# A change to a kernel

A Trainium2 kernel in Tile. Each change is traced through the code before it is run; then its result is given, and at the end why.

## The inputs

From the reference program:

~~~python
D_MODEL = 1024
BATCH = 1
SEQ = 512
DEPTH = 2
CHUNK = 64
N_MIXERS = 2
N_LAYERS_A = (DEPTH + 1) // 2
N_LAYERS_B = DEPTH // 2
A_HEADS = 8
A_HEAD_DIM = 64
A_V_DIM = 2 * A_HEAD_DIM
Q_BLOCK = 128
T5_BUCKETS = 32
T5_MAX_DIST = 1024
B_HEADS = 16
B_HEAD_DIM = D_MODEL // B_HEADS
LEFT_CHUNKS = 8
BAND = (LEFT_CHUNKS + 1) * CHUNK
MAX_REL = 256
N_EXPERTS = 16
N_GROUPS = 4
E_PER_GROUP = N_EXPERTS // N_GROUPS
TOPK_GROUPS = 1
TOP_K = 2
D_FF_EXPERT = 512
NORM_EPS = 1e-6
NEG_INF = -1e30
kernel_name = "hybrid_diffattn_chunkattn_grouped_moe"
_drawn_inputs = setup_inputs
def setup_inputs(seed: int = 0) -> dict:
    key = jax.random.key(seed)
    ks = jax.random.split(key, 24)
    D, F, E = D_MODEL, D_FF_EXPERT, N_EXPERTS
    nrm = lambda k, shape, s: jax.random.normal(k, shape, jnp.float32) * s
    gain = lambda k, shape: 1.0 + 0.02 * jax.random.normal(k, shape, jnp.float32)
    return {
        "x": nrm(ks[0], (BATCH, SEQ, D), 1.0),
        "c": nrm(ks[1], (BATCH, D), 1.0),
        "ada_w": nrm(ks[2], (DEPTH, D, 6 * D), 0.5 * D ** -0.5),
        "ada_b": nrm(ks[3], (DEPTH, 6 * D), 0.01),
        "norm_mix_g": gain(ks[4], (DEPTH, D)),
        "norm_ffn_g": gain(ks[5], (DEPTH, D)),
        "t5_bias": nrm(ks[6], (T5_BUCKETS, A_HEADS), 0.2),
        "a_w_qkv": nrm(ks[7], (N_LAYERS_A, D, 3 * D), D ** -0.5),
        "a_q_gain": gain(ks[8], (N_LAYERS_A, A_HEAD_DIM)),
        "a_k_gain": gain(ks[9], (N_LAYERS_A, A_HEAD_DIM)),
        "a_lambda": nrm(ks[10], (N_LAYERS_A, 4, A_HEAD_DIM), 0.1),
        "a_subln_g": gain(ks[11], (N_LAYERS_A, A_V_DIM)),
        "a_w_o": nrm(ks[12], (N_LAYERS_A, D, D), D ** -0.5),
        "b_w_qkv": nrm(ks[13], (N_LAYERS_B, D, 3 * D), D ** -0.5),
        "b_q_gain": gain(ks[14], (N_LAYERS_B, B_HEAD_DIM)),
        "b_k_gain": gain(ks[15], (N_LAYERS_B, B_HEAD_DIM)),
        "b_rel_bias": nrm(ks[16], (N_LAYERS_B, B_HEADS, 2 * MAX_REL + 1), 0.2),
        "b_w_o": nrm(ks[17], (N_LAYERS_B, D, D), D ** -0.5),
        "router_w": nrm(ks[18], (D, E), D ** -0.5),
        "router_bias": nrm(ks[19], (E,), 0.01),
        "moe_w_gate": nrm(ks[20], (DEPTH, E, D, F), D ** -0.5),
        "moe_w_up": nrm(ks[21], (DEPTH, E, D, F), D ** -0.5),
        "moe_w_down": nrm(ks[22], (DEPTH, E, F, D), F ** -0.5),
    }
def setup_inputs(seed=0):
    import zlib
    import numpy as np
    out = dict(_drawn_inputs(seed))
    spreads = {}
    factors = {'norm_mix_g': 4.612,
     'a_q_gain': 7.605,
     'a_k_gain': 5.93,
     'a_subln_g': 3.519,
     'b_q_gain': 8.0,
     'b_k_gain': 8.0,
     'b_rel_bias': 4.97}
    for name, (base, spread) in spreads.items():
        noise = np.random.default_rng([zlib.crc32(name.encode()), seed]).standard_normal(out[name].shape)
        drawn = base * np.exp(spread * noise) if base else spread * noise
        out[name] = __import__('jax').numpy.asarray(drawn.astype(out[name].dtype))
    for name, factor in factors.items():
        out[name] = (out[name] * factor).astype(out[name].dtype)
    return out
~~~

## The kernel

This version passes the check below. Parts that the changes do not touch are left out, as marked.

~~~python
import math
from contextlib import ExitStack
from itertools import islice
import numpy as np
import concourse.bass as bass
import concourse.tile as tile
from concourse import mybir
from concourse._compat import with_exitstack
F32 = mybir.dt.float32
F32R = mybir.dt.float32r
BF = mybir.dt.bfloat16
F16 = mybir.dt.float16
# ... lines 13 to 18 left out
D = 1024
S = 512
NT = S // 128
# ... lines 22 to 31 left out
class Ring:
    def __init__(self, nc, pool, tag, bufs):
        self.nc, self.pool, self.tag, self.bufs = nc, pool, tag, bufs
        self.todo, self.ready, self.live = [], [], []
# ... lines 36 to 38 left out
    def pump(self):
        while len(self.live) < self.bufs and self.todo:
# ... lines 41 to 45 left out
            self.todo.pop(0)
# ... lines 47 to 52 left out
    def take(self):
        return self.ready.pop(0)
    def done(self, t):
# ... lines 56 to 58 left out
        while self.live and self.live[0][1]:
            self.live.pop(0)
        self.pump()
def run_streams(streams):
    live = [[g, float(tot), 0.0] for g, tot in streams]
    while live:
# ... lines 65 to 78 left out
):
    nc = tc.nc
    V, A, P, G = nc.vector, nc.scalar, nc.tensor, nc.gpsimd
# ... lines 82 to 85 left out
    ringp = ctx.enter_context(tc.tile_pool(name="ring", bufs=1))
# ... lines 87 to 97 left out
    def bg_step(n=1, q=None):
        for _ in range(n):
            v = q if q is not None else fin_bg or bg
            if v:
                v.pop(0)()
# ... lines 103 to 117 left out
    def rsqrt_g(n, src, scale, eps):
# ... lines 119 to 123 left out
        for _ in range(3):
# ... lines 125 to 153 left out
    A.activation(cth, ccol, AF.Exp, scale=-1.0)
    V.tensor_scalar(cth, cth, 1.0, None, op0=OP.add)
# ... lines 156 to 158 left out
    ring = Ring(nc, ringp, "ring", R_A)
# ... lines 160 to 187 left out
    def mixer_items(l):
        items = []
        for n in range(len(BLOCKS)):
            new = [ada_item(*al.pop(0)) for _ in range(ada_after[l][n])]
# ... lines 192 to 195 left out
    ring.add([ada_item0(0, i) for i in range(4)] + [w_item(0, BLOCKS[0])] + [ada_item0(1, i) for i in range(4)]
             + mixer_items(0))
# ... lines 198 to 201 left out
    def square(t, nb, sq):
        A.activation(sq, xs[:, t, 512 * nb:512 * nb + 512], AF.Square, accum_out=ssq[:, t, nb:nb + 1])
# ... lines 204 to 209 left out
    V.tensor_scalar(ident, jp, 0.0, None, op0=OP.is_equal)
    before = const.tile([128, 128], F16)
    V.tensor_scalar(before, jp, 0.0, None, op0=OP.is_gt)
# ... lines 213 to 216 left out
    slot1 = const.tile([128, 128], BF)
# ... lines 218 to 223 left out
    aux = const.tile([128, NT, NE, 5], BF)
# ... lines 225 to 254 left out
    def gains(rws, lamb, lpr):
# ... lines 256 to 261 left out
        A.activation(lam2[:, 2:4], lam2[:, 0:2], AF.Exp)
# ... lines 263 to 267 left out
    wsp = ctx.enter_context(tc.tile_pool(name="wsp", bufs=4))
    def split_half(raw, k, scale=None, eng=V, later=None):
        s = slice(1024 * k, 1024 * k + 1024)
        hi = wsp.tile([128, 1024], F32R, tag="whi", name="whi")
        lo = wsp.tile([128, 1024], F32R, tag="wlo", name="wlo")
# ... lines 273 to 275 left out
        A.activation(hi, raw[:, s], AF.Copy)
        if later is None:
            eng.tensor_sub(lo, raw[:, s], hi.bitcast(F32))
        else:
            later.append(lambda: eng.tensor_sub(lo, raw[:, s], hi.bitcast(F32)))
        return hi, lo
# ... lines 282 to 330 left out
    def cols_first(h):
        cols(0, mod_ps[2], [(n, h, 2 * h + n) for n in (1, 0)])
        if h:
            mod_ps.pop(0)
# ... lines 335 to 343 left out
    def ada_next(l, g, j, acc):
        if ada_tot:
            ada_tot.pop()()
# ... lines 347 to 355 left out
        for k in range(2):
# ... lines 357 to 359 left out
            elif k:
                A.activation(acc[k], w, AF.Copy, scale=cj)
# ... lines 362 to 368 left out
    def ada_end(l, g):
        mr = mod_ps[1]
        V.tensor_add(mr, mod_ps.pop(0), mr)
        at = (((1, 2), (0, 0)), ((2, 2),), ((3, 0),))[g]
# ... lines 373 to 389 left out
    def mixer(l, on_half, on_x, before_tail, tail_side, first):
        stk, st = ExitStack(), ExitStack()
        attk = stk.enter_context(tc.tile_pool(name="attk", bufs=1))
        att = st.enter_context(tc.tile_pool(name="att", bufs=1))
# ... lines 394 to 401 left out
        xn = [htp.tile([128, D], F32, tag="big", name="big", bufs=4) for _ in range(NT)]
# ... lines 403 to 405 left out
        for t, b in enumerate(xn):
            if t % 2:
                A.activation(b, xs[:, t, :], AF.Copy, scale=rs[:, t:t + 1])
            else:
                V.tensor_scalar(b, xs[:, t, :], rs[:, t:t + 1], None, op0=OP.mult)
        while first_low:
            first_low.pop(0)()
        if l == 0:
            v0, v1 = (att.tile([128, NT * 256], F32, tag="v", name="v", bufs=2) for _ in range(2))
# ... lines 415 to 439 left out
        def acc_j(j):
            wh, wl = cur[j // 4]
            w = slice(256 * (j % 4), 256 * (j % 4) + 256)
            for t in range(NT):
                for i, (a, b) in enumerate(((hT_hi, wh), (hT_lo, wh), (hT_hi, wl))):
                    P.matmul(acc[t][:, :256], a[:, j, 128 * t:128 * t + 128], b[:, w],
                             start=(j == 0 and i == 0), stop=(j == 7 and i == 2))
        def turn_j(j):
# ... lines 448 to 452 left out
            A.activation(hT_hi[:, j, :], b, AF.Identity, scale=sj, bias=bj)
            if j % 2:
                A.activation(f, b, AF.Identity, scale=sj, bias=bj)
# ... lines 456 to 486 left out
        for t in range(NT):
            A.activation(raw0[:, t, :], acc[t][:, :256], AF.Copy)
# ... lines 489 to 517 left out
        def post_qk(i, q, raw):
            sq = htp.tile([128, NT, 256], F32, tag="big", name="big", bufs=4)
            A.activation(sq, raw, AF.Square)
# ... lines 521 to 529 left out
        def wo_split(q, nb):
# ... lines 531 to 533 left out
            if nb == 1:
                ring.done(wo_raw.pop(q))
        def wo_block():
# ... lines 537 to 540 left out
            for nb in range(2):
                ns = slice(512 * nb, 512 * nb + 512)
                for t2 in range(0, NT, 2):
                    banks = [bank("mm", 2) for _ in range(2)]
                    for q in range(3):
                        hi, lo = wo_parts[q, nb]
                        ohi, olo = oT[q]
                        for t, ps in zip((t2, t2 + 1), banks):
                            ts_ = slice(128 * t, 128 * t + 128)
                            k = 0
                            for j in range(2):
                                w = slice(512 * j, 512 * j + 512)
                                for a, b in ((ohi, hi), (olo, hi), (ohi, lo)):
# ... lines 554 to 560 left out
                            if pe_bg and n_y % 3 == 0:
                                pe_bg.pop(0)()
# ... lines 563 to 568 left out
        def main_block(n):
# ... lines 570 to 573 left out
            parts, _ = state["cur"]
            nxt = load_split(n + 1) if n + 1 < 12 else None
            adas = [ada_list.pop(0) for _ in range(ada_after[l][n])]
# ... lines 577 to 589 left out
            def tick():
# ... lines 591 to 593 left out
                if pe_bg and n_y in (3, 6, 9):
                    pe_bg.pop(0)()
                if side and n_y >= slots_[-len(side)] and n_y in slots_:
                    side.pop(0)()
# ... lines 598 to 600 left out
            for t in range(NT):
                ts_ = slice(128 * t, 128 * t + 128)
                if kind == "qkv":
                    ps = bank("mm", 2)
                    k = 0
                    for j in range(8):
                        hi, lo = parts[j // 4]
                        w = slice(256 * (j % 4), 256 * (j % 4) + 256)
                        for a, b in ((hT_hi, hi), (hT_lo, hi), (hT_hi, lo)):
                            P.matmul(ps[:, :256], a[:, j, ts_], b[:, w], start=(k == 0), stop=(k == 23))
                            k += 1
                            if k == 24:
                                A.activation(raw[:, t, :], ps[:, :256], AF.Copy)
# ... lines 614 to 616 left out
                else:
                    ohi, olo = oT[q]
                    for nb in range(2):
# ... lines 620 to 622 left out
                        hi, lo = parts[nb]
                        for j in range(2):
                            w = slice(512 * j, 512 * j + 512)
                            for a, b in ((ohi, hi), (olo, hi), (ohi, lo)):
# ... lines 627 to 636 left out
            while side:
                side.pop(0)()
            while pe_bg and kind == "wo":
                pe_bg.pop(0)()
# ... lines 641 to 648 left out
        def flush_post():
# ... lines 650 to 652 left out
            i, q, raw = state.pop("post")
            tiles = []
            for pr in range(2):
                hi, lo = (att.tile([128, S], F32R, tag=f"{'qk'[i]}T{n}", name=f"{'qk'[i]}T{n}", bufs=3 - i)
                          for n in "hl")
# ... lines 658 to 660 left out
                if i == 0:
                    h, m = (v.rearrange("p (t i) -> p t i", i=128) for v in (hi, lo))
                    A.activation(h, flip(b), AF.Copy, scale=gain[:, l, :])
                    V.scalar_tensor_tensor(m, flip(b), gain[:, l, :], h.bitcast(F32), op0=OP.mult, op1=OP.subtract)
                else:
                    A.activation(hi, b, AF.Copy)
                    V.tensor_sub(lo, b, hi.bitcast(F32))
                tiles.append((hi, lo))
# ... lines 669 to 675 left out
        def att_stream(q):
# ... lines 677 to 679 left out
            def scores(pr, qt):
# ... lines 681 to 683 left out
                pst = [bank("s", 2) for _ in range(2)]
# ... lines 685 to 691 left out
                for m in range(2):
                    T = Tt[2 * q + pr, 0 if l == 0 else m]
# ... lines 694 to 697 left out
                    A.activation(p[:, :nk], p[:, :nk], AF.Exp, scale=-1.0, bias=st_[:, m:m + 1],
# ... lines 699 to 718 left out
            def turn(pr, qt, pl):
                nk = 128 * (qt + 1)
                r = []
                for m, p in enumerate(pl):
# ... lines 723 to 727 left out
                    if m == 0:
                        A.activation(pT[:, :nk], b[:, :nk], AF.Copy)
# ... lines 730 to 747 left out
            def finish_a(pr):
# ... lines 749 to 751 left out
                on = att.tile([128, 4, 128], F32, tag="on", name="on", bufs=1)
                A.activation(on, ob[pr], AF.Copy)
                s4 = small.tile([128, 4], F32, tag="s4", name="s4")
                osq = small.tile([128, 128], F16, tag="osq", name="osq", bufs=1)
                for t in range(NT):
                    A.activation(osq, on[:, t, :], AF.Square, accum_out=s4[:, t:t + 1])
# ... lines 758 to 760 left out
                    fin_bg.append(lambda t=t: V.scalar_tensor_tensor(
                        on[:, t, :], on[:, t, :], r4[:, t:t + 1], subg, op0=OP.mult, op1=OP.mult))
                return on
            def parts_o(ohi, olo, pr, b):
                oh_ = ohi[:, pr, :].rearrange("p (t i) -> p t i", i=128)
                A.activation(oh_, flip(b), AF.Copy)
                V.tensor_sub(olo[:, pr, :].rearrange("p (t i) -> p t i", i=128), flip(b), oh_.bitcast(F32))
            def finish_b(ohi, olo, pr, on):
                if on is None:
                    return
                bg_step(len(fin_bg), fin_bg)
                b = bank("tr", 2)
                for t in range(NT):
                    P.transpose(b[:, 128 * t:128 * t + 128], on[:, t, :], ident)
                parts_o(ohi, olo, pr, b)
            state["finish_b"] = finish_b
            steps = [(pr, qt) for pr in range(2) for qt in range(NT)]
            scored, turned_, fin = {}, {}, state.pop("fin", None)
            wait = 3 if q < 3 else 2
            for i in range(len(steps) + 3):
                if i - 1 in scored:
                    pr, qt, pl, st_ = scored[i - 1]
                    scored[i - 1] = pr, qt, weigh(pr, qt, pl, st_)
                if fin:
                    wait -= 1
                    if wait == 0:
                        finish_b(*fin)
                        fin = None
                if i - 3 in turned_:
                    pr, qt, pT = turned_.pop(i - 3)
                    values(pr, qt, pT)
                    if qt == NT - 1:
                        fin, wait = (ohi, olo, pr, finish_a(pr)), 3
                if i - 2 in scored:
                    pr, qt, pl = scored.pop(i - 2)
                    turned_[i - 2] = pr, qt, turn(pr, qt, pl)
                if i < len(steps):
                    pr, qt = steps[i]
                    if qt == 0:
                        load_T(2 * q + pr + 1)
                    scored[i] = scores(pr, qt)
                yield 1.0
            state["fin"] = fin
        def att_cost():
            return 11.0
        idx = {b: n for n, b in enumerate(BLOCKS)}
        groups = []
        for q in range(4):
            groups.append([idx["qkv", i, q] for i in range(3)])
        groups.append([idx["wo", 0, 0]])
        load_T(0)
        groups[0] = groups[0][1:]
        post_qk(0, 0, raw0)
        for n, ns in enumerate(groups):
            main = main_stream(ns)
            held = 7 if l == 0 and n == 4 else 0
            streams = [(islice(main, 24 - held) if held else main, 4 * 2600.0 * (3 * (1.15 if l else 0.95) if n == 4 else len(ns)))]
            if 1 <= n <= 4:
                streams.append((att_stream(n - 1), att_cost()))
            if n == 3:
                while ada_tot:
                    ada_tot.pop()()
                while l and pe_bg:
                    pe_bg.pop(0)()
                state["g1"] = att.tile([128, D], F32, tag="g1", name="g1", bufs=1)
                G.dma_start(state["g1"], bc_row(modd, l * 6 * D + 2 * D, D))
            run_streams(streams)
            for _ in main:
                pass
            flush_post()
            if n == 4:
                state["finish_b"](*state.pop("fin"))
            if n == 3:
                hst.close()
                state["o"] = before_tail()
        st.close()
        return stk, main_stream([idx["wo", 0, 3]])
    UNITS = [(v,) for v in range(NS + NL)]
    for i in range(NP):
        UNITS.insert(NS + 2 * i, (NS + NL + i, NE - 1 - i))
# ... lines 841 to 847 stand in the diff
        def gu(w, v, h):
            return lambda: (v < NS or "t" in ids) and [src(w, v).rearrange("o (h p j) f -> p (o h) j f", p=128, j=4)[:, h]]
        def dn(v, h):
            return lambda: (v < NS or "t" in ids) and [src(moe_w_down, v).rearrange("o (p h d) f -> p (o h) d f", p=128, h=2)[:, h]]
        it = []
        for u in range(NU + 1):
            up, down = [], []
            if u < NU:
                k = "raw" if u in TWO else "gu"
# ... lines 857 to 863 stand in the diff
    first = None
    for l in range(2):
        tp, mst, rst = (ExitStack() for _ in range(3))
        hs = dram.tile([S, D], F32, name=f"hs{l}")
        xb = dram.tile([S, D], F32, name=f"xb{l}")
        srw = small.tile([128, NE], F32, tag="srw", name="srw", bufs=2)
        rstd = small.tile([128, NT], F32, tag="rstd", name="rstd", bufs=2)
        T = {}
        def before_tail():
            T["y"] = mst.enter_context(tc.tile_pool(name="yrows", bufs=1, side="right"))
            T["ring"] = Ring(nc, mst.enter_context(tc.tile_pool(name="mring", bufs=1, side="right")), "mring", R_M)
            T["ss"] = small.tile([128, NT, 2], F32, tag="ssx", name="ssx")
            ring.add([a for _, a, w in items if w == 0])
            T["ring"].add([a for _, a, w in items if w == 1])
            if l == 0:
                ring.add([w_item(1, BLOCKS[0])] + mixer_items(1))
            return T["y"]
        split_q, down_q, open_ = [], [], []
        ids, rows_of = {}, {}
        def expert(v):
            if v not in rows_of:
                rows_of[v] = nc.values_load(ids["t"][0:1, v:v + 1], engines=[mybir.EngineType.SP], min_val=0, max_val=NE - 1)
            return rows_of[v]
        items = weights_items(l, ids, expert)
        pieces = list(items)
        def ring_of(w):
            return (ring, T["ring"], T.get("ring2"))[w]
        def pass_on():
            while pieces and pieces[0][0] == "dn":
                r = ring_of(pieces.pop(0)[2])
                down_q.append((r, r.take()))
        def split_next(eng=V, later=None):
            if open_:
                r, raw = open_.pop()
                split_q.append(split_half(raw, 1, eng=eng, later=later))
                if later is None:
                    r.done(raw)
                else:
                    later.append(lambda: r.done(raw))
                return
            pass_on()
            if pieces and pieces[0][0] == "gu":
                r = ring_of(pieces.pop(0)[2])
                raw = r.take()
                split_q.append(split_half(raw, 0, eng=eng, later=later))
                open_.append((r, raw))
        def raw_next():
            pass_on()
            k, _, w = pieces.pop(0)
            assert k == "raw"
            return ring_of(w), ring_of(w).take()
        late = []
        def on_start():
            p = T["p"]
            T["rwa"] = p.tile([128, 8, 32], F32, name="rwa")
            V.tensor_mul(T["rwa"], rw, mcol[:, l, 3, :, None].to_broadcast([128, 8, 32]))
            m = p.tile([128, NE, 8], F32, name="rwm")
            V.tensor_mul(m.rearrange("p e j -> p j e"), rw[:, :, 0:NE], mcol[:, l, 2, :, None].to_broadcast([128, 8, NE]))
            V.tensor_reduce(srw, m, axis=AX.X, op=OP.add)
            T["lg"] = bank("o", 1)
        def on_half(t, nb, ps):
            A.activation(ps, xs[:, t, 512 * nb:512 * nb + 512], AF.Square, accum_out=T["ss"][:, t, nb:nb + 1])
        def on_cols(t, k):
            if k == 0:
                T["hT"] = T["p"].tile([128, 8, 128], F32, name="hTr", tag="hTr", bufs=1)
            b = bank("tr", 2)
            for j in range(4):
                P.transpose(b[:, 128 * j:128 * j + 128], xs[:, t, 512 * k + j:512 * k + 512:4], ident)
            if t == NT - 1:
                A.activation(T["hT"][:, 4 * k:4 * k + 4, :], b, AF.Copy)
            else:
                V.tensor_copy(T["hT"][:, 4 * k:4 * k + 4, :], b)
        def on_row(t):
            last = t == NT - 1
            for o in rsqrt1(T["ss"][:, t, 0:1], T["ss"][:, t, 1:2], rstd[:, t:t + 1], V if last else G):
                o()
            h = T["p"].tile([128, D], F32, tag="h", name="h", bufs=3)
            def rows():
                A.activation(h, xs[:, t, :], AF.Copy, scale=rstd[:, t:t + 1])
                nc.sync.dma_start(hs[128 * t:128 * t + 128, :], h)
# ... lines 944 to 955 left out
        def on_x(t, nb):
            if t + nb == 0:
                on_start()
            elif nb:
# ... lines 960 to 963 left out
                if t < NT - 1:
                    T.pop("keep")()
# ... lines 966 to 968 left out
            if t == NT:
                on_router(NT - 1)
                T["lsb"] = T["p"].tile([128, 128], F32, name="lsb")
                A.activation(T["lsb"], T["lg"][:, 0:128], AF.Copy)
                late.pop(0)()
        ast, tail = mixer(l, on_half, on_x, before_tail, 2 * [lambda: split_next(G)], first)
        T["ring2"] = Ring(nc, rst.enter_context(tc.tile_pool(name="mring2", bufs=1, side="right")), "mring2", R_N)
        T["ring2"].add([a for _, a, w in items if w == 2])
        T["p"] = tp.enter_context(tc.tile_pool(name="trans", bufs=1, side="right"))
        for _ in tail:
# ... lines 979 to 987 left out
        A.activation(sc, sc, AF.Exp, scale=-1.0)
# ... lines 989 to 995 left out
        V.tensor_scalar(sc, sc, 1.0, None, op0=OP.add)
# ... lines 997 to 1029 left out
        V.tensor_scalar(top, rk, 2.0, None, op0=OP.is_lt)
# ... lines 1031 to 1042 left out
        idx = rt.tile([128, NU], I32, name="idx")
        idx2 = rt.tile([128, NP], I32, name="idx2")
        wsl = rt.tile([128, NU], F32, name="wsl")
        oneh = {}
        def slot_rows(u, dt=BF):
            if dt == BF:
                o = oneh[u] = rt.tile([128, NT, 128], BF, tag="oneh", name="oneh", bufs=5)
            else:
                o = oneh[-u] = mp.tile([128, NT, 128], F32, tag="oneh32", name="oneh32")
# ... lines 1052 to 1066 left out
        def slots(u, i=True, w=True):
# ... lines 1068 to 1082 left out
            if u in TWO:
                k = TWO.index(u)
                V.tensor_scalar(idx2[:, k:k + 1], b[:, 0:1], upper, None, op0=OP.add)
            g = mp.tile([128, NR, 3], F32, tag="wg", name="wg")
# ... lines 1087 to 1102 left out
        slots(0, w=False)
        gather(0)
        sst.close()
        mp = mst.enter_context(tc.tile_pool(name="moe", bufs=1))
# ... lines 1107 to 1152 left out
        PAIR = (NU - 2, NU - 1)
        spread = {}
        def pair_cols(e):
# ... lines 1156 to 1158 left out
            spread[e] = mp.tile([128, NT, 128], F32R, tag=f"spread{e - PAIR[0]}", name="spread")
            A.activation(spread[e], b, AF.Copy)
        hgT, gps, ups, he, heT = {}, {}, {}, {}, {}
        def turned(src, k):
            b = bank("tr", 2)
            for j in range(4):
                P.transpose(b[:, 128 * j:128 * j + 128], src[:, 512 * k + j:512 * k + 512:4], ident)
            return b
        def t_row(b, i, f):
            A.activation(f, b[:, 128 * (i % 4):128 * (i % 4) + 128], AF.Identity,
                         scale=mcol[:, l, 3, i:i + 1], bias=mcol[:, l, 2, i:i + 1])
        def t_parts(src, step=4):
            hi = mp.tile([128, 8, 128], F32R, tag="hgTh", name="hgTh")
            lo = mp.tile([128, 8, 128], F32R, tag="hgTl", name="hgTl")
            for k in range(2):
                b = turned(src, k)
                f = mp.tile([128, 4, 128], F32, tag="hgTf", name="hgTf")
                for j in range(0, 4, step):
                    r, s = slice(j, j + step), slice(4 * k + j, 4 * k + j + step)
                    for i in range(j, j + step):
                        t_row(b, 4 * k + i, f[:, i, :])
                    A.activation(hi[:, s, :], f[:, r, :], AF.Copy)
                    V.tensor_sub(lo[:, s, :], f[:, r, :], hi[:, s, :].bitcast(F32))
            return hi, lo
        def t_whole(src):
            f = mp.tile([128, 8, 128], F32, tag="hgTh", name="hgTw")
            for k in range(2):
                b = turned(src, k)
                for j in range(4):
                    t_row(b, 4 * k + j, f[:, 4 * k + j, :])
            return f
        def t_unit(u):
            src = hgs[u % HG]
            return t_parts(src) if len(UNITS[u]) == 1 else t_whole(src)
        def t_mid(src, pool):
            d = pool.tile([128, 4, 128], F32, tag="heT", name="heT")
            A.activation(d, turned(src, 0), AF.Copy)
            return d
        def three(o, lh, ll, wh, wl, first, last):
            for i, (a, b) in enumerate(((lh, wh), (ll, wh), (lh, wl))):
                P.matmul(o, a, b, start=(first and i == 0), stop=(last and i == 2))
        def pair(b, lhs, w, first, last):
            for h in range(2):
                s = slice(64 * h, 64 * h + 64)
                P.matmul(b[s, :], lhs[:, s], w[h], start=first, stop=last)
        def half(lhs, tag):
            b = bank(tag, 2)
            if not isinstance(lhs, tuple):
                for k in range(2):
                    ws = [raw_next() for _ in range(2)]
                    for j in range(4):
                        pair(b, lhs[:, 4 * k + j, :], [w[:, 512 * j:512 * j + 512] for _, w in ws],
                             k == 0 and j == 0, k == 1 and j == 3)
                    for r, w in ws:
                        r.done(w)
                return b
            while len(split_q) < 2:
                split_next()
            for k in range(4):
                wh, wl = split_q.pop(0)
                for j in range(2):
                    w = slice(512 * j, 512 * j + 512)
                    three(b, lhs[0][:, 2 * k + j, :], lhs[1][:, 2 * k + j, :], wh[:, w], wl[:, w],
                          k == 0 and j == 0, k == 3 and j == 1)
                split_next()
            return b
        def act1(g, pool, tag="th", bufs=2):
            t = pool.tile([128, FF], F32, tag=tag, name="th", bufs=bufs)
            A.activation(t, g, AF.Tanh, scale=0.5)
            V.scalar_tensor_tensor(t, t, 1.0, g, op0=OP.add, op1=OP.mult)
            return t
        def act2(t, u, pool):
            V.scalar_tensor_tensor(t, t, 0.5, u, op0=OP.mult, op1=OP.mult)
            return t
        def evac_y(w, banks, y):
            for nb in range(2):
                s = slice(512 * nb, 512 * nb + 512)
                V.scalar_tensor_tensor(y[:, s], banks[nb], w, g2[:, s], op0=OP.mult, op1=OP.mult)
            return y
        def overflow():
            cv = nc.values_load(flag[0:1, 0:1], min_val=-128, max_val=S)
            with tc.If(cv > 0):
                with tc.tile_pool(name="ovf", bufs=1) as op_:
                    gate_weights()
                    pe4 = op_.tile([128, NT], F32, name="pe4")
                    rm = op_.tile([128, 1], F32, name="rm")
# ... lines 1245 to 1251 stand in the diff
                    wbuf = [mp.tile([128, 512], F32, tag=f"spread{i}", name="wbuf") for i in range(2)]
                    G.memset(hgo, 0.0)
                    with tc.For_i(0, NE, 1) as ev:
                        V.tensor_copy(pe4, posm[:, :, bass.ds(ev, 1)])
                        V.tensor_scalar(rm, less[:, bass.ds(ev, 1)], -128.0, None, op0=OP.add)
                        V.tensor_scalar(pe4, pe4, rm, None, op0=OP.add)
                        V.tensor_copy(ax4, aux[:, :, bass.ds(ev, 1), :])
                        wsrc = [w[l, bass.ds(ev, 1)].rearrange("o (h p j) f -> p (o h) j f", p=128, j=4)
                                for w in (moe_w_gate, moe_w_up, moe_w_down)]
                        def piece(i, j, nb):
                            w = wbuf[(j + nb) % 2]
                            nc.sync.dma_start(w, wsrc[i][:, j // 4, j % 4, 512 * nb:512 * nb + 512])
                            return w
                        with tc.For_i(0, NT, 1):
                            for t in range(NT):
                                V.tensor_scalar(oho[:, t, :], slot1, pe4[:, t:t + 1], None, op0=OP.is_equal)
                            slot_sums(oho, ax4, ixo, wso)
                            G.indirect_dma_start(out=hgo, out_offset=None, in_=hs,
                                                 in_offset=bass.IndirectOffsetOnAxis(ap=ixo, axis=0),
                                                 bounds_check=S - 1, oob_is_err=False)
                            for k in range(2):
                                b = turned(hgo, k)
                                for i in range(4 * k, 4 * k + 4):
                                    t_row(b, i, hTo[:, i, :])
                            gb, ub = bank("mm", 2), bank("s", 2)
                            for i, bb in enumerate((gb, ub)):
                                for j in range(8):
                                    P.matmul(bb, hTo[:, j, :], piece(i, j, 0), start=(j == 0), stop=(j == 7))
                            heo = act2(act1(gb, mp, "hgTf", 1), ub, mp)
                            heTo = t_mid(heo, mp)
                            ob = [bank("o", 1), bank("ada", 1)]
                            for j in range(4):
                                for nb in range(2):
                                    P.matmul(ob[nb], heTo[:, j, :], piece(2, j, nb), start=(j == 0), stop=(j == 3))
                            scatter(ixo, evac_y(wso, ob, yo))
                            V.tensor_scalar(pe4, pe4, -128.0, None, op0=OP.add)
        def load_rows():
            for t in range(NT):
                nc.sync.dma_start(xs[:, t, :], xb[128 * t:128 * t + 128, :])
        TILES = [(t, nb) for nb in range(2) for t in range(NT)]
        ysplit, cb = {}, {}
        def split_y(e, banks):
            y = T["y"].tile([128, D], F32, tag="y", name="y", bufs=2)
            hi = wsp.tile([128, D], F32R, tag="whi", name="whi")
            lo = wsp.tile([128, D], F32R, tag="wlo", name="wlo")
            for nb in range(2):
                s = slice(512 * nb, 512 * nb + 512)
                V.scalar_tensor_tensor(y[:, s], banks[nb], wsl[:, e:e + 1], g2[:, s], op0=OP.mult, op1=OP.mult)
                A.activation(hi[:, s], y[:, s], AF.Copy)
                V.tensor_sub(lo[:, s], y[:, s], hi[:, s].bitcast(F32))
            ysplit[e] = (hi, lo)
        def combine(e, tiles):
            for c in tiles:
                t, nb = c
                if e == PAIR[0]:
                    n = TILES.index(c) // 2
                    cb[c] = bank(("mm", "s", "tr", "o" if c == TILES[6] else "ada")[n], 2 if n < 3 else 1)
                for k in range(2):
                    P.matmul(cb[c], spread[e][:, t, :], ysplit[e][k][:, 512 * nb:512 * nb + 512],
                             start=(e == PAIR[0] and k == 0), stop=(e == PAIR[1] and k == 1))
        def next_slots(e):
            if e + 2 < PAIR[0]:
                slots(e + 2)
            if e + 2 < NU:
                gather(e + 2)
            if e in (4, 6):
                slots(PAIR[e // 2 - 2])
            if e in (5, 7):
                pair_cols(PAIR[e // 2 - 2])
        T.pop("keep")()
        G.dma_start(g2, bc_row(modd, l * 6 * D + 5 * D, D))
        keep_busy(4)
        places()
        low = []
        split_next(later=low)
        split_next(later=low)
        overflow()
        order_experts()
        slot_rows(1)
        slots(1, w=False)
        gather(1)
        for o in low:
            o()
        hgT[0] = t_parts(hgs[0], 2)
        gate_weights()
        moved(posm[:, :, NS:], NT)
        for e in range(NU + 1):
            if e and e + 2 < PAIR[0]:
                slot_rows(e + 2)
            if e in (4, 6):
                slot_rows(PAIR[e // 2 - 2])
            if e in (5, 7):
# ... lines 1344 to 1363 stand in the diff
            if e + 1 < NU:
                hgT[e + 1] = t_unit(e + 1)
            if 0 < e <= NS:
                slots(e - 1, i=False)
            if not e:
                next_slots(e)
                continue
            if e == NU:
                combine(PAIR[0], TILES[:6])
            pass_on()
# ... lines 1374 to 1386 stand in the diff
                        pair(b, hT_[0][:, j, :], [v[:, c] for _, v in raws[2 * (j // 2):2 * (j // 2) + 2]], j == 0, j == 3)
                    else:
                        P.matmul(b, hT_[0][:, j, :], raws[j // 2 - len(raws)][1][:, c], start=(j == 0), stop=(j == 3))
                yb2.append(b)
            for r, wd in raws:
                r.done(wd)
            while len(split_q) < 4 and (open_ or pieces and pieces[0][0] != "raw"):
                split_next()
            next_slots(e)
            if e - 1 in PAIR:
                split_y(e - 1, yb2)
            else:
                y = T["y"].tile([128, D], F32, tag="y", name="y", bufs=2)
                evac_y(wsl[:, e - 1:e], yb2, y)
                if two:
                    scatter(idx[:, e - 1:e], y, 64)
                    scatter(idx2[:, TWO.index(e - 1):TWO.index(e - 1) + 1], y)
                else:
                    scatter(idx[:, e - 1:e], y)
            if e == NU - 2:
                load_rows()
        combine(PAIR[0], TILES[6:])
        for c in TILES:
            combine(PAIR[1], [c])
            t, nb = c
            s = slice(512 * nb, 512 * nb + 512)
            V.tensor_add(xs[:, t, s], xs[:, t, s], cb.pop(c))
            if l == 0:
                square(t, nb, mp.tile([128, 512], F32, tag="th", name="sq", bufs=2))
            else:
                nc.sync.dma_start(out.rearrange("b (t p) d -> p (b t) d", p=128)[:, t, s], xs[:, t, s])
        first = first_parts() if l == 0 else None
        rst.close()
        mst.close()
def _t5_onehot():
    rel = np.arange(RELW) - S
    nb, mx = 16, 8
    n = np.abs(rel)
    nf = np.maximum(n, 1).astype(np.float32)
    large = mx + (np.log(nf / np.float32(mx)) / np.float32(math.log(1024 / mx)) * np.float32(nb - mx)).astype(np.int32)
    b = np.where(rel > 0, nb, 0) + np.where(n < mx, n, np.minimum(large, nb - 1))
    return (np.arange(32)[:, None] == b[None, :]).astype(np.float32)
_INS = ["x", "c", "ada_w", "ada_b", "norm_mix_g", "norm_ffn_g", "t5_bias",
        "a_w_qkv", "a_q_gain", "a_k_gain", "a_lambda", "a_subln_g", "a_w_o",
        "b_w_qkv", "b_q_gain", "b_k_gain", "b_rel_bias", "b_w_o",
        "router_w", "router_bias", "moe_w_gate", "moe_w_up", "moe_w_down"]
_OUTS = [((1, S, D), "float32")]
def kernel(**inputs):
    import concourse.bacc as _bacc
    import concourse.tile as _tile
    from concourse.bass_utils import run_bass_kernel_spmd as _run
    nc = _bacc.Bacc("TRN2", target_bir_lowering=False, num_devices=1)
    arrays, args = {}, []
    ins = dict(inputs)
    ins["t5_onehot"] = _t5_onehot()
    for name in _INS + ["t5_onehot"]:
        a = np.ascontiguousarray(ins[name])
        arrays[f"in_{name}_dram"] = a
        args.append(nc.dram_tensor(f"in_{name}_dram", a.shape, mybir.dt.from_np(a.dtype),
                                   kind="ExternalInput").ap())
    for i, (shape, dtype) in enumerate(_OUTS):
        args.append(nc.dram_tensor(f"out_{i}_dram", shape, mybir.dt.from_np(np.dtype(dtype)),
                                   kind="ExternalOutput").ap())
    with _tile.TileContext(nc) as tc:
        trunk_kernel(tc, *args)
    r = _run(nc, [arrays], core_ids=[0])
    return r.results[0]["out_0_dram"]
~~~

## The check

Each version is built for the chip and then run in the instruction-level simulator with its race detector on. The run must end, and the outputs must be finite and agree with the reference within bounds. A version can fail by a data race, a semaphore race, a deadlock, NaN or inf, wrong values, a read of memory that it has not written, or a refusal by the build. The simulator fills memory that was never written with NaN and refuses most reads of bytes that still belong to an earlier tile. Tile gives a tile its slot at its first write; tiles of one tag take their slots in the order in which the code first writes them, while other ready work may be reordered; a deadlock over slots is found when the kernel is built.

## Change 1, to the kernel above

~~~diff
--- before.py
+++ after.py
@@ -841,7 +841,7 @@
     NU = len(UNITS)
     TWO = [u for u in range(NU) if len(UNITS[u]) == 2]
     def n_split(u):
-        return 1 if u and u not in TWO else 0
+        return 0 if not u or u in TWO else 1 if u == NU - 1 else 2
     def weights_items(l, ids, expert):
         def src(w, v):
             return w[l, v:v + 1] if v < NS else w[l, bass.ds(expert(v), 1)]
@@ -857,7 +857,7 @@
                 up = [(k, gu(w, v, h)) for w in (moe_w_gate, moe_w_up) for h in range(2) for v in UNITS[u]]
             if u:
                 down = [("gu" if h < n_split(u - 1) else "dn", dn(v, h)) for h in range(2) for v in UNITS[u - 1]]
-            it += up[:4] + down[:1] + up[4:] + down[1:] if u in TWO else up + down
+            it += up[:4] + down + up[4:] if u in TWO else up + down
         n = R_A + R_M + R_N
         return [(k, a, 0 if i % n < R_A else 1 if i % n < R_A + R_M else 2) for i, (k, a) in enumerate(it)]
     R_M, R_N = 5, 4
@@ -1245,7 +1245,7 @@
                     ax4 = op_.tile([128, NT, 5], BF, name="ax4")
                     ixo = op_.tile([128, 1], I32, name="ixo")
                     wso = op_.tile([128, 1], F32, name="wso")
-                    oho = mp.tile([128, NT, 128], BF, tag="heTh", name="oho")
+                    oho = mp.tile([128, NT, 128], BF, tag="heTl", name="oho")
                     hgo = T["y"].tile([128, D], F32, tag="y", name="hgo", bufs=2)
                     yo = mp.tile([128, D], F32, tag="hgTl", name="yo")
                     hTo = yo.rearrange("p (j i) -> p j i", i=128)
@@ -1344,20 +1344,25 @@
                 slot_rows(PAIR[e // 2 - 2], F32)
             if e < NU:
                 g = half(hgT[e], "mm")
-                if pieces and pieces[0][0] == "gu" and e in TWO:
-                    split_next()
-                    split_next()
+                if e in TWO:
+                    for _ in range(2 * n_split(e - 1)):
+                        split_next()
                 th = act1(g, mp)
             if not e:
                 slot_rows(2)
             if e:
-                f = t_mid(he.pop(e - 1), mp)
-                heT[e - 1] = [f]
-                if n_split(e - 1):
-                    hi, lo = (mp.tile([128, 2, 128], F32R, tag=f"heT{n}", name=f"heT{n}") for n in "hl")
-                    A.activation(hi, f[:, 0:2, :], AF.Copy)
-                    V.tensor_sub(lo, f[:, 0:2, :], hi.bitcast(F32))
-                    heT[e - 1] += [hi, lo]
+                b, n = turned(he.pop(e - 1), 0), n_split(e - 1)
+                heT[e - 1] = [None, None, None]
+                if n < 2:
+                    heT[e - 1][0] = mp.tile([128, 4, 128], F32, tag="heT", name="heT")
+                    A.activation(heT[e - 1][0], b, AF.Copy)
+                if n:
+                    lo = mp.tile([128, 4, 128], F32R, tag="heTl", name="heTl")
+                    hi, lo = (lo[:, 0:2], lo[:, 2:4]) if n < 2 else (mp.tile([128, 4, 128], F32R, tag="heT", name="heTh"), lo)
+                    bv = b.rearrange("p (j i) -> p j i", i=128)[:, 0:2 * n]
+                    A.activation(hi, bv, AF.Copy)
+                    V.tensor_sub(lo, bv, hi.bitcast(F32))
+                    heT[e - 1][1:] = hi, lo
             if e < NU:
                 u = half(hgT[e], "s")
                 he[e] = act2(th, u, mp)
@@ -1374,13 +1379,15 @@
             two = len(UNITS[e - 1]) == 2
             hT_ = heT.pop(e - 1)
             raws = [down_q.pop(0) for _ in range(4 if two else 2 - n_split(e - 1))]
+            while len(split_q) < 2 * n_split(e - 1):
+                split_next()
             parts = [split_q.pop(0) for _ in range(2 * n_split(e - 1))]
             yb2 = []
             for nb in range(2):
                 b = bank("o" if nb == 0 else "ada", 1)
                 w = slice(512 * nb, 512 * nb + 512)
                 for j, (wh, wl) in enumerate(parts):
-                    three(b, hT_[1][:, j, :], hT_[2][:, j, :], wh[:, w], wl[:, w], j == 0, False)
+                    three(b, hT_[1][:, j, :], hT_[2][:, j, :], wh[:, w], wl[:, w], j == 0, j == 3)
                 for j in range(len(parts), 4):
                     c = slice(D * (j % 2) + 512 * nb, D * (j % 2) + 512 * nb + 512)
                     if two:
~~~

### Trace

1. The hunks, in the diff's order.
 - `n_split(u)` now returns 0 for unit 0 and pairs, 1 for `NU - 1`, and 2 for every other single. It was 1 for all those singles.
 - In `weights_items`, a pair's list becomes `up[:4] + down + up[4:]`. The piece kinds and ring indices shift.
 - `oho` moves from tag `heTh` to `heTl`, in pool `mp`.
 - After the gate half of a pair, `2 * n_split(e - 1)` calls of `split_next()` replace two guarded calls.
 - The middle transpose `b` stays in its "tr" bank and is read directly. `heT[e-1]` becomes a three-entry list over tags `heT` and `heTl`.
 - A new `while` tops up `split_q` before the down parts are popped.
 - The last flag of `three` becomes `j == 3`.

2. Do piece kinds and consumers agree? `down` marks "gu" for `h < n_split(u - 1)`.
 - n=2 gives two gu pieces, four halves, and no raws, since `2 - n_split(e - 1)` is 0. `parts` takes 4.
 - n=1 gives one gu and one dn, so 2 parts and 1 raw.
 - Unit 0 gives 2 dn, so 0 parts and 2 raws.
 - A pair gives 4 dn and `4 if two`.
 The counts agree in all four cases.

3. Row mapping for n=2. `dn` uses `(p h d)` with h=2, and F=512 over p=128 makes d=2, so piece h, column block d, holds row 4p+2h+d. `split_half(raw, k)` cuts 1024 columns, which is exactly d=k. The queue therefore holds j=0,1,2,3 in order. `turned` uses stride 4 from j, so partition p of block j is column 4p+j of he. The contraction rows match for all four j.

4. The accumulation group.
 - n=2: `for j in range(4, 4)` is empty. Start is `j == 0 and i == 0`, and stop is j=3, i=2, closing the group of 12 matmuls.
 - n=1: j in `three` reaches only 1, so no early stop. Then j=2,3 run from `raws[j // 2 - len(raws)]` = `raws[0]`, with stop at 3 and start `j == 0` false.
 - n=0: the first loop is empty and start/stop come from the second loop.
 One start per accumulation group in every case, so the `first_mm` clearing that the Trainium skill describes for PSUM happens once per group.

5. Which heT entries exist when read?
 - n=0 and n=1: `n < 2` writes `[0]` in full from `b`.
 - n=1: j=2,3 read `[0]`, while `[1]` and `[2]` are `lo[:, 0:2]` and `lo[:, 2:4]` of one tile. `hi, lo = (...)` evaluates its right side with the old `lo`, so the two slices are disjoint. `bv` covers blocks 0:2, and ACT writes hi before DVE writes lo.
 - n=2: `[0]` is None, and nothing reads it because the second loop is empty. `bv` covers 4 blocks, all written by the four transposes.
 No unwritten byte and no None is reached.

6. Operand legality. `V.tensor_sub(lo, bv, hi.bitcast(F32))` has one PSUM input, one SBUF input, and SBUF output. The Trainium skill allows VectorE at most one tensor input from PSUM, which holds here. ACT reading PSUM and writing SBUF is legal. GpSimd does not touch `b`. The hi and lo tiles are F32R written by ACT and DVE, and their weights come from `split_half` as F32R. In the n=1 group the f32 and f32r matmuls mix on one bank, each with matching operand types.

7. Do ACT and DVE collide on the "tr" bank? For n=1, ACT copies all, ACT makes hi, and DVE then subtracts. DVE needs hi, so it follows ACT. The next writer of that slot is a tile write, which waits on every reader of `b`. At `e == NU`, `combine(PAIR[0], TILES[:6])` takes two "tr" banks after those readers are already in the code. No cycle arises there.

8. Running `split_q`, first trips. `low` adds 2 halves to the 2 from `tail_side`. e=0 keeps 4 ahead and ends with four halves of up1. At e=1 the up half ends with `split_next` passing down0's two dn pieces to `down_q`, then taking up2 if it is gu. n_split(0)=0, so the new `while` asks for 0 and nothing is popped from a wrong unit. Here unit 2 is a pair, so the head is "raw" and the tail loop adds nothing.

9. Middle trip, single after single. `split_q` holds 4 at the start. Gate and up each pop 4 and refill 4, so after the up half it holds exactly the four halves of down(e-1). The `while` has nothing to do, 4 are popped, and the tail loop takes up(e+1). With a lookahead of only 2, the `while` would take the remaining two from the same two pieces. Order is preserved.

10. Pair trip. Can the `while` spin for ever against a "raw" head? Before a pair, unit e-1's trip ends with "raw" at the head. Its own down halves (n=2) were popped, or its dn pieces passed on, so `split_q` and `open_` are empty. The gate half takes four raws, leaving `down` at the head. For n=2, the four `split_next` calls take gu, its second half, gu, its second half. `split_q` is 4, `open_` is empty, and the head is `up[4:]`. `raw_next` meets "raw" and its assert holds. At the `while` the length is 4, so it does not enter. Had the old order stayed, the second gu would have sat after `up[4:]`; the list hunk removes that. If a pair followed unit 0, n is 0 and `pass_on` inside `raw_next` moves the dn pieces.

11. Single after a pair. up(e), then four dn, then up(e+1). After the up half `down_q` has 4, n=0, and parts is empty. This agrees with `two`.

12. Last trips. In e=NU-1, four parts of down(NU-2) are popped. The tail takes the two halves of down(NU-1), passes the dn, and ends with pieces empty. In e=NU n=1, length 2 is enough, and one raw is in `down_q`.

13. `wsp` has 4 buffers per tag. Four parts are live at once, and no further `whi` is written until their matmuls are in the code. At e=NU-1 live tiles are 2 halves plus `ysplit[PAIR[0]]`. At e=NU `split_y` adds the fourth. `ysplit[PAIR[0]]` is read by `combine(PAIR[0], TILES[:6])` with no later `whi` needed first, and by `combine(PAIR[0], TILES[6:])` only after `split_y` has written that fourth, for which `bufs=4` has room. No slot wait depends on a later reader.

14. Weight rings. Pieces and `add` follow the same list, so each `take` returns its own piece even though ring indices shift. Taking item i needs items up to i-n in that ring done. In the pair trip the gate raws are done before the downs are taken, and each split piece is done at its second half. Earlier the dn piece stayed held until the down stage, so fewer slots are held now. The body of `pump` is left out; no new demand on it is visible.

15. Tags and space. `heTh` (1024 bytes) disappears and `heTl` grows from 1024 to 2048, while `heT` stays 2048. Net growth is zero on the printed lines. `oho` is 4·128·2 = 1024 bytes and fits `heTl`. Its readers are inside `overflow()`, before the first `heTl` write of the expert loop. `heT` and `heTl` are each one slot (pool bufs=1), written in trip e after the previous trip's down matmuls. Whether left-out lines use `heTh` or a scope-level `n` cannot be seen.

16. Numbers. Blocks j=2,3 of the singles with n=2 move from plain fp32 to three F32R products, the scheme already used for gate and up. Only the lo·lo term is dropped, which is small. `split_y` and the scatters are untouched.

17. Weighing. No fault was met. The riskiest new access is the four-part read through `parts`, with its possible starvation at a pair. It is closed by `up[:4] + down + up[4:]` together with the `2 * n_split(e - 1)` splits. The residual risk lies in left-out lines. The forecast is that the version passes.

Verdict before the run: it passes the check (chance of passing: 88 in 100).

### Result

The version passed the check. It also gave the right result on a Trainium2 chip.

## Why change 1 passed

A near version deadlocked:

~~~text
DeadlockException: Deadlock detected!
Tile whi_6604 (needed by I-6607, InstActivation from kernel.py::1300) is waiting for a slot of tag 'whi' (without tag= or offset=, a tile's tag is its name) of pool 'wsp' (bufs=4); all of that tag's slots are held by whi_6587, whi_6591, whi_6595, whi_6599.
Tile ring_6774 (needed by I-6775, InstDMACopy from kernel.py::50) is waiting for a slot of tag 'ring' (without tag= or offset=, a tile's tag is its name) of pool 'ring' (bufs=3); all of that tag's slots are held by ring_6305, ring_6328, ring_6364.
If the tiles on a line above must be live at the same time, raise bufs= for their tag or give some of them another tag.
[cut]
~~~

From that version to this one:

~~~diff
--- before.py
+++ after.py
@@ -842,5 +842,5 @@
     TWO = [u for u in range(NU) if len(UNITS[u]) == 2]
     def n_split(u):
-        return 2 if u and u not in TWO else 0
+        return 0 if not u or u in TWO else 1 if u == NU - 1 else 2
     def weights_items(l, ids, expert):
         def src(w, v):
@@ -1352,13 +1352,16 @@
                 slot_rows(2)
             if e:
-                if n_split(e - 1):
-                    b = turned(he.pop(e - 1), 0)
-                    hi = mp.tile([128, 4, 128], F32R, tag="heT", name="heTh")
+                b, n = turned(he.pop(e - 1), 0), n_split(e - 1)
+                heT[e - 1] = [None, None, None]
+                if n < 2:
+                    heT[e - 1][0] = mp.tile([128, 4, 128], F32, tag="heT", name="heT")
+                    A.activation(heT[e - 1][0], b, AF.Copy)
+                if n:
                     lo = mp.tile([128, 4, 128], F32R, tag="heTl", name="heTl")
-                    A.activation(hi, b, AF.Copy)
-                    V.tensor_sub(lo, b, hi.bitcast(F32))
-                    heT[e - 1] = [None, hi, lo]
-                else:
-                    heT[e - 1] = [t_mid(he.pop(e - 1), mp)]
+                    hi, lo = (lo[:, 0:2], lo[:, 2:4]) if n < 2 else (mp.tile([128, 4, 128], F32R, tag="heT", name="heTh"), lo)
+                    bv = b.rearrange("p (j i) -> p j i", i=128)[:, 0:2 * n]
+                    A.activation(hi, bv, AF.Copy)
+                    V.tensor_sub(lo, bv, hi.bitcast(F32))
+                    heT[e - 1][1:] = hi, lo
             if e < NU:
                 u = half(hgT[e], "s")
@@ -1385,5 +1388,5 @@
                 w = slice(512 * nb, 512 * nb + 512)
                 for j, (wh, wl) in enumerate(parts):
-                    three(b, hT_[1][:, j, :], hT_[2][:, j, :], wh[:, w], wl[:, w], j == 0, False)
+                    three(b, hT_[1][:, j, :], hT_[2][:, j, :], wh[:, w], wl[:, w], j == 0, j == 3)
                 for j in range(len(parts), 4):
                     c = slice(D * (j % 2) + 512 * nb, D * (j % 2) + 512 * nb + 512)
~~~

The tightest place is trip `NU - 1`, on tag `whi` (and `wlo`) of pool `wsp`, `bufs=4`. The loop `while len(split_q) < 4 and (...)` splits the last unit's down pieces before `split_y(e - 1, yb2)` needs one more `whi` for `PAIR[0]`. The parts split there are multiplied only in trip `NU`.

In the near version `n_split(NU - 1)` was 2, so four halves filled the tag and `split_y` asked for a fifth. The message shows it: `whi_6604`, needed by the `InstActivation` of line 1300, which is the `A.activation(hi[:, s], y[:, s], AF.Copy)` of `split_y`, waits while `whi_6587`, `whi_6591`, `whi_6595` and `whi_6599` hold all four. Those are released only by the last unit's matmuls. The code writes those matmuls in trip `NU`, after `combine(PAIR[0], TILES[:6])`, which reads the tile that waits. The message lists no "o" or "ada" bank as waiting, and it does not print the step that holds the matmuls back. The waiting `ring_6774` is likely downstream.

`1 if u == NU - 1 else 2` leaves two halves and one raw piece. Two halves plus `ysplit[PAIR[0]]` make three, and `split_y` of `PAIR[1]` in trip `NU` is at most the fourth.

The deciding rule, that a slot is given at a tile's first write and a cycle is found while building, comes from the check and the message.

The trace in hindsight. The forecast was right. Step 13 decided it: "At e=NU-1 live tiles are 2 halves plus `ysplit[PAIR[0]]`", with `split_y` adding the fourth in trip `NU`, against `bufs=4`. Recounted, that holds, and so does step 12, where the tail loop takes only two halves and passes the dn piece. Step 17 ranked the pair trip as the riskiest place; the near version instead broke at the slots counted in step 13. Step 14 rested partly on the left-out body of `pump`, and step 15 on unseen uses of `heTh`; the pass settles both doubts.

To carry over. When a change makes more split pieces run ahead in a pool shared with a later tile, count at the last trips the tiles held ahead plus that tile against `bufs`, and check whether the readers that would free the tiles held ahead stand in the code after readers of that later tile.
